# A change to a kernel

A Trainium2 kernel in raw Bass. Each change is traced through the code before it is run; then its result is given, and at the end why.

## The inputs

From the reference program:

~~~python
D_MODEL = 1024
BATCH = 1
SEQ = 256
DEPTH = 2
PLE_DIM = 256
N_MIXERS = 2
D_FF = 2816
FFN_HALF = 0.5
MLA_HEADS = 16
MLA_Q_RANK = 512
MLA_KV_RANK = 256
MLA_NOPE = 64
MLA_ROPE = 32
MLA_V = 64
ROPE_THETA = 10000.0
FOX_HEADS = 16
FOX_HEAD_DIM = 64
Q_BLOCK = 128
EPS = 1e-6
N_MLA_LAYERS = (DEPTH + N_MIXERS - 1) // N_MIXERS
N_FOX_LAYERS = DEPTH // N_MIXERS
DEPTH_2 = 1
BRANCH_W = D_MODEL // 2
POOL_WINDOWS = (2, 4, 8, 16)
N_POOL_GROUPS = len(POOL_WINDOWS)
POOL_GROUP_W = BRANCH_W // N_POOL_GROUPS
DILATED_GROUPS = ((128, 1), (512, 4), (2048, 16))
N_ATT_GROUPS = len(DILATED_GROUPS)
HEAD_DIM = 64
HEADS_PER_GROUP = BRANCH_W // HEAD_DIM
N_ATT_HEADS = N_ATT_GROUPS * HEADS_PER_GROUP
QKV_W = N_ATT_HEADS * HEAD_DIM
NUM_BUCKETS = 32
MAX_DISTANCE = 1024
IN_W = 2 * BRANCH_W + 3 * QKV_W + BRANCH_W + 2 * D_MODEL
RMS_EPS = 1e-6
NEG_INF = -1e30
_drawn_inputs = setup_inputs
def setup_inputs(seed=0):
    out = dict(first_inputs(seed))
    for name, value in second_inputs(seed + 1).items():
        if name != "x":
            out[name + "_2"] = value
    return out
def setup_inputs(seed=0):
    import zlib
    import numpy as np
    out = dict(_drawn_inputs(seed))
    spreads = {}
    factors = {'mla_g_q_lat': 3.292,
     'mla_g_qn': 3.404,
     'mla_g_kn': 3.43,
     'fox_g_qn': 3.068,
     'fox_g_kn': 2.706,
     'norm_gain_2': 3.971,
     'b_gate_2': 28.701,
     'rel_bias_2': 4.641,
     'pool_scale_2': 3.137}
    for name, (base, spread) in spreads.items():
        noise = np.random.default_rng([zlib.crc32(name.encode()), seed]).standard_normal(out[name].shape)
        drawn = base * np.exp(spread * noise) if base else spread * noise
        out[name] = __import__('jax').numpy.asarray(drawn.astype(out[name].dtype))
    for name, factor in factors.items():
        out[name] = (out[name] * factor).astype(out[name].dtype)
    return out
~~~

## The kernel

This version passes the check below. Parts that the changes do not touch are left out, as marked.

~~~python
from contextlib import ExitStack
import numpy as np
import concourse.bass as bass
from concourse import mybir
F32 = mybir.dt.float32
F32R = mybir.dt.float32r
BF16 = mybir.dt.bfloat16
I32 = mybir.dt.int32
ALU = mybir.AluOpType
ACT = mybir.ActivationFunctionType
AX = mybir.AxisListType.X
P = 128
S = 256
NT = S // P
# ... lines 15 to 49 left out
def plan():
# ... lines 51 to 59 left out
    order = [("n0", "norm"), ("f0", "ffn"), ("n1", "norm"), ("mla", "mla"), ("n2", "norm"),
# ... lines 61 to 73 left out
PLAN, NGROUPS = plan()
# ... lines 75 to 80 left out
    before = {"mla": (1, 1, 1, 0), "fox": (0, 0, 0, 3), "b2": (0, 0, 0, 2)}
# ... lines 82 to 100 left out
def build(nc, I, out):
    with ExitStack() as ctx:
        def sem(name):
            return ctx.enter_context(nc.semaphore(name))
# ... lines 105 to 210 left out
        zh = x("zh", [P, DK, S], F32R)
        zl = x("zl", [P, DK, S], F32R)
        gts = x("gts", [P, NT, 2 * D])
        o_g = (2 * 3 * NT * 512 + 2 * DK * S) * 4
        bands = x("bands", [P, 2, 4, S], offset=o_g)
        u = x("u", [P, NT, 512], offset=o_g + 8 * 1024)
        plT = x("plT", [P, 4, S], offset=o_g + 12 * 1024)
        wp = x("wp", [P, 4, P], offset=o_g + 16 * 1024)
        pr2 = x("pr2", [P, 2, 512])
        pT2 = x("pT2", [P, 2, 512])
        win = x("win", [P, 2, 1024])
        prow = pr2[0:1, 0, 0:S]
        o_t = o_g + 16 * 1024 + 4 * P * 4
        yah = x("yah", [P, 4, S], F32R, offset=o_t)
        yal = x("yal", [P, 4, S], F32R, offset=o_t + 4 * S * 4)
        bg = x("bg", [P, 4, 512], offset=o_t + 8 * 1024)
        x = region()
        orev = x("orev", [P, NT, 512])
        otmp = x("otmp", [P, NT, 512])
        cmb = x("cmb", [P, 4, NT * NH2])
        x("gap", [P, 1], offset=12 * 1024 - 32)
        mg = x("mg", [P, NT, D])
        wide = [mg[:, 0, :].rearrange("p (t n) -> p t n", t=NT), mg[:, 1, :].rearrange("p (t n) -> p t n", t=NT),
                otmp[:, :, :]]
        yt = orev[:, :, :].rearrange("p t (k n) -> p (t k) n", k=2)
        fg = x("fg", [P, D])
        top[0] = x_at
        oraw = sb("oraw", [P, G3, H8 // 2, S])
        qT2 = sb("qT2", [P, 512])
        kT2 = sb("kT2", [P, 512])
        top[0] = x_at
        ybh = sb("ybh", [P, 4, S], F32R)
        ybl = sb("ybl", [P, 4, S], F32R)
        s_a = hn[:, 0, :].rearrange("p (t n) -> p t n", t=NT)
        s_b = hn[:, 1, :].rearrange("p (t n) -> p t n", t=NT)
        acc_t = ctx.enter_context(nc.psum_tensor("acc", [P, NT, 2, 512], F32))
        M = ctx.enter_context(nc.psum_tensor("misc", [P, 4, 512], F32))
        scratch = nc.dram_tensor("bias_repeated", (H8, NRUN, RUN, 128), F32, kind="Internal")
        decay_d = nc.dram_tensor("decay_rows", (NT, H, P), F32, kind="Internal")
# ... lines 250 to 256 stand in the diff
        ph_done = sem("ph_done")
        oh_done = sem("oh_done")
        first_hi = sem("first_hi")
        first_lo = sem("first_lo")
        quarter_lo = sem("quarter_lo")
        p_in = sem("p_in")
        raw_in = [sem(f"raw_in{i}") for i in range(RING)]
        piece_in = [sem(f"piece_in{i}") for i in range(DK + 2)]
        piece_hi = sem("piece_hi")
        piece_lo = sem("piece_lo")
        warm_set = sem("warm_set")
        hi_done = sem("hi_done")
        lo_done = sem("lo_done")
        w_used = sem("w_used")
        acc_ready = sem("acc_ready")
        acc_read = [sem(f"acc_read{i}") for i in range(2)]
        m_ready = [sem(f"m_ready{i}") for i in range(4)]
        m_read = [sem(f"m_read{i}") for i in range(4)]
        proj_ready = sem("proj_ready")
        h_added = sem("h_added")
        sq_done = sem("sq_done")
        rstd_done = sem("rstd_done")
        xh_done = sem("xh_done")
        silu_done = sem("silu_done")
        turned_done = sem("turned_done")
        ah_done = sem("ah_done")
        al_done = sem("al_done")
        gate_done = sem("gate_done")
        lat_sq = sem("lat_sq")
        lat_rstd = sem("lat_rstd")
        lh_done = sem("lh_done")
        kv_ready = sem("kv_ready")
        h_half = sem("h_half")
        out_half = sem("out_half")
        sq_half = sem("sq_half")
        early_y = sem("early_y")
        hi_half = sem("hi_half")
        lo_half = sem("lo_half")
# ... lines 295 to 330 left out
        def tile_ready(eng, q, t, g, i=0, di=0):
            if t == 0 or g is None:
                eng.wait_ge(acc_ready, q + 1 + di * i)
            else:
                eng.wait_ge(w_used, g + 1 + 2 * di * i)
# ... lines 336 to 347 left out
        def copy_kv(eng, fill, t, n):
# ... lines 349 to 351 left out
            for dst, part in ((dk, src[:, :, 0:NOPE]), (dv, src[:, :, NOPE:])):
                if eng is nc.scalar:
                    c = nc.scalar.activation(dst, part, ACT.Copy, scale=lrs[:, 1, t:t + 1])
                else:
                    c = nc.vector.tensor_scalar(dst, part, lrs[:, 1, t:t + 1], None, ALU.mult)
            c.then_inc(acc_read[fill % 2], 1)
        @block.sync
        def _(sp):
            def room(g, i=0):
                if g >= RING + 2:
                    sp.wait_ge(lo_done, g - RING - 1 + RING * i)
                elif g >= RING:
                    sp.wait_ge(piece_lo, 4 * (g - RING + 1))
            def fetch(g, parts, i=0):
                room(g, i)
                for dst, src in parts:
                    sp.dma_start(dst, src).then_inc(raw_in[g % RING], 16)
            def tall(g, w, row, col, n=512):
                dst = raw[:, g % RING, 0:4 * n].rearrange("p (k n) -> p k n", k=4)
                src = w[row:row + 512, col:col + n].rearrange("(k p) n -> p k n", p=P)
                fetch(g, [(dst[:, 2 * j:2 * j + 2, :], src[:, 2 * j:2 * j + 2, :]) for j in range(2)])
            def wide(g, w, row, col=0):
                dst = raw[:, g % RING, :].rearrange("p (k n) -> p k n", k=2)
                src = w[row:row + 256, col:col + D].rearrange("(k p) n -> p k n", p=P)
                fetch(g, [(dst[:, j:j + 1, :], src[:, j:j + 1, :]) for j in range(2)])
            def gate_up(g, w, k, c, i=0):
                dst = raw[:, g % RING, :].rearrange("p (k u n) -> p k u n", k=4, u=2)
                fetch(g, [(dst[:, :, j, :], w[512 * k:512 * k + 512, bass.ds(c * 256 + j * FF, 256)]
                           .rearrange("(k p) n -> p k n", p=P)) for j in range(2)], i)
            def ffn(name, w_in, w_out):
                g0 = PLAN[name][0]
                peel = 3 if g0 == 0 else 1
                for c in range(peel):
                    for k in range(2):
                        if g0 or 2 * c + k > 2:
                            gate_up(g0 + 2 * c + k, w_in, k, c)
                            continue
                        for j in range(4):
                            m = 8 * c + 4 * k + j
                            sp.dma_start(raw[:, m // 4, 512 * j:512 * j + 512].rearrange("p (u n) -> p u n", u=2),
# ... lines 392 to 399 stand in the diff
                            gate_up(g0 + 2 * (peel + c) + k, w_in, k, i * 2 + peel + c, i)
# ... lines 401 to 409 stand in the diff
            for k in range(2):
                tall(g + k, I["mla_w_in"][0], 512 * k, QR, LAT - QR)
            for k in range(2):
                tall(g + 2 + k, I["mla_w_in"][0], 512 * k, 0)
            for c in range(2):
                wide(g + MLA_KV[c], I["mla_w_ukv"][0], 0, D * c)
                for n in (2 * c, 2 * c + 1):
                    tall(g + MLA_Q[n], I["mla_w_uq"][0], 0, 4 * DQ * n, 4 * DQ)
            for k in range(4):
                wide(g + 10 + k, I["mla_w_o"][0], 256 * k)
            ffn("f1", I["ffn2_w_in"][0], I["ffn2_w_out"][0])
            def ple(name, i):
                g = PLAN[name][0]
                for k in range(4):
                    wide(g + k, I["ple_w_gate"][i], 256 * k)
                wide(g + 4, I["ple_w_proj"][i], 0)
            ple("p0", 0)
            ffn("f2", I["ffn1_w_in"][1], I["ffn1_w_out"][1])
            g = PLAN["fox"][0]
            for n, c in enumerate(FOX_CHUNKS):
                for k in range(2):
                    tall(g + fox_group(n) + k, I["fox_w_in"][0], 512 * k, 512 * c)
                if n == 0:
                    dst = raw[:, (g + 2) % RING, 0:DK * H].rearrange("p (k n) -> p k n", k=DK)
                    src = I["fox_w_in"][0][:, 3 * D:3 * D + H].rearrange("(k p) n -> p k n", p=P)
                    fetch(g + 2, [(dst[:, 4 * j:4 * j + 4, :], src[:, 4 * j:4 * j + 4, :]) for j in range(2)])
            for k in range(4):
                wide(g + 13 + k, I["fox_w_o"][0], 256 * k)
            ffn("f3", I["ffn2_w_in"][1], I["ffn2_w_out"][1])
            ple("p1", 1)
            g = PLAN["b2"][0]
            for c, (what, j) in enumerate(B2_CHUNKS):
                for k in range(2):
                    tall(g + 2 * c + k, I["w_in_2"][0], 512 * k, B2_COL[what] + 512 * j)
            for n, (w, ks) in enumerate([("w_proj_a_2", 2), ("w_proj_b_2", 2), ("w_out_2", 4)]):
                for k in range(ks):
                    wide(g + 32 + 2 * n + k, I[w][0], 256 * k)
            sp.wait_ge(y_done, 1)
            for n in range(2):
                sp.dma_start(by_position(n), hn[RUN * n:RUN * n + RUN, 0, :]).then_inc(y_out, 16)
            sp.wait_ge(y_done, NT + 1)
            sp.dma_start(by_position(2), hn[0:RUN, 1, :]).then_inc(y_out, 16)
# ... lines 452 to 459 stand in the diff
                q = {1: PLAN["f0"][1] + 12, 2: PLAN["mla"][1] + 11 + H, 3: PLAN["f1"][1] + 12,
                     5: PLAN["f2"][1] + 12, 6: PLAN["fox"][1] + 8, 7: PLAN["f3"][1] + 12,
                     9: PLAN["b2"][1] + B2_OUT + 1}[r]
                eng.wait_ge(acc_read[q % 2], acc_reads(q) - 1 + t)
        def x_cols(x, r, k, t):
            if r == 8:
                x = zh if x is xh else zl
                return x[:, k, :].rearrange("p (a t j) -> p a t j", a=RES, t=NT)[:, :, t, :]
            return x[:, k, t * P:(t + 1) * P]
        def place(r, k, t):
            return (2 * t + k // 4, k % 4) if r in (0, 8) else (2 * t + k % 2, k // 2)
        def turned(r, k, t):
            b, i = place(r, k, t)
            m = M[:, b, i * P:(i + 1) * P]
            return m.rearrange("p (j a) -> p a j", a=RES) if r == 8 else m
        BY_FEATURES = [(t, k) for k in range(DK) for t in range(NT)]
        SMALL = 8
        TURN_AT = {"n1": 4}
        FIRST_SILU = {"f0": 0, "f1": 1, "f2": 2, "f3": 3}
        OH = {"mla": 0, "fox": 2, "b2": 2 + PAIRS}
        @block.tensor
        def _(pe):
            warm = hn[:, 1, 0:320].bitcast(BF16)
            pe.wait_ge(warm_set, 1)
            for _ in range(9):
                pe.matmul(acc(1, 1), warm[:, 0:P], warm[:, P:P + 512], start=True, stop=True)
            def wait_group(g, i=0):
                pe.wait_ge(lo_done, g - 1 + RING * i)
            def open_acc(q, i=0):
                if q >= 2:
                    pe.wait_ge(acc_read[q % 2], acc_reads(q - 2) + 2 * i)
            def open_tile(q, t):
                if q >= 2:
                    pe.wait_ge(acc_read[q % 2], acc_reads(q - 2) - 1 + t)
            def open_m(b, reads):
                if reads:
                    pe.wait_ge(m_read[b], reads)
            def products(dst, hi, lo, rhs_h, rhs_l, first, last):
                pe.matmul(dst, hi, rhs_h, start=first, stop=False)
                pe.matmul(dst, hi, rhs_l, start=False, stop=False)
                return pe.matmul(dst, lo, rhs_h, start=False, stop=last)
            def tall_group(g, q, ah_, al_, k0, kts, n, first, last, x_wait=None):
                s = g % RING
                for k in range(kts):
                    if x_wait:
                        for t in range(NT):
                            x_wait(t, k0 + k)
                    for t in range(NT):
                        mm = products(acc(q, t)[:, 0:n], ah_[:, k0 + k, t * P:(t + 1) * P],
                                      al_[:, k0 + k, t * P:(t + 1) * P],
                                      wh[:, s, k * n:(k + 1) * n], wl[:, s, k * n:(k + 1) * n],
                                      first and k == 0, last and k == kts - 1)
                        if last and t == 0 and k == kts - 1:
# ... lines 513 to 546 left out
            def wide_stage(g0, q, ah_, al_, kts, k_first=0, x_wait=None, between=None, tiled=False,
# ... lines 548 to 552 left out
                for t in range(NT):
# ... lines 554 to 556 left out
                    for j in range(last + 1):
                        if t == 0 and j != by_half:
                            wait_group(g0 + j)
                        wide_tile(g0 + j, q, t, ah_, al_, k_first + 2 * j, j == 0, j == last,
                                  between if t and j == last else None, x_wait)
            def turn(b, cols, src, rows=P, m=ident):
                return pe.transpose(M[0:rows, b, cols], src, m[:, :])
            def turn_rows(name, t, rows=h, opened=None):
# ... lines 565 to 567 left out
                for k in range(DK):
                    o = (k // 2) * P
                    mm = turn(2 * t + k % 2, slice(o, o + P), rows[:, t, k * P:(k + 1) * P])
                    if k >= DK - 2:
                        mm.then_inc(m_ready[2 * t + k % 2], 1)
            def turn_h(name, r):
                def work():
                    rows_ready(pe, r, 0)
                    turn_rows(name, 0)
                return work
            def x_wait(name):
                rd = PLAN[name][3]
                return lambda t, k: pe.wait_ge(m_read[2 * t + k % 2], rd[2 * t + k % 2] + k // 2 + 1)
            def turn_half(name, t, n):
                b = 2 * t + n
                open_m(b, PLAN[name][3][b])
                for k in range(4 * n, 4 * n + 4):
                    o = (k % 4) * P
                    mm = turn(b, slice(o, o + P), h[:, t, k * P:(k + 1) * P])
                mm.then_inc(m_ready[b], 1)
            def ready_by_position(t, k):
                if (t, k) == (0, 2):
                    rows_ready(pe, 8, 1)
                    turn_half("n8", 1, 1)
                b, i = place(8, k, t)
                pe.wait_ge(m_read[b], PLAN["n8"][3][b] + i + 1)
            def first_fill(name, r, g, q, n=512):
                ready = x_wait(name)
                for t in range(NT):
                    open_tile(q, t)
                    for k in range(DK):
                        if t == 0 and k == TURN_AT.get(name, DK - 2):
                            rows_ready(pe, r, 1)
                            turn_rows(name, 1)
                        if t == 0 and k % 4 == 0:
                            wait_group(g + k // 4)
                        ready(t, k)
                        s, c = (g + k // 4) % RING, (k % 4) * n
                        mm = products(acc(q, t)[:, 0:n], xh[:, k, t * P:(t + 1) * P],
                                      xl[:, k, t * P:(t + 1) * P], wh[:, s, c:c + n], wl[:, s, c:c + n],
                                      k == 0, k == DK - 1)
                        if t == 0 and k == DK - 1:
                            mm.then_inc(acc_ready, 1)
# ... lines 611 to 624 stand in the diff
                        b, i = place(0, k, t)
                        pe.wait_ge(m_read[b], i + 1)
                        mm = products(acc(0, t), xh[:, k, t * P:(t + 1) * P], xl[:, k, t * P:(t + 1) * P],
                                      wh[:, k // 4, w], wl[:, k // 4, w], k == 0, k == DK - 1)
                        if t == 0 and k == DK - 1:
                            mm.then_inc(acc_ready, 1)
                    if k % 4 == 3:
                        mm.then_inc(w_used, 1)
            def third_group(t, k):
                if k == 3:
                    wait_group(2)
                else:
                    pe.wait_ge(piece_lo, DK + k + 1)
            def ffn(name, nname, r, after, r_after):
                g0, q0, _, _ = PLAN[name]
                def chunk(c, i=0):
                    q, g = q0 + c, g0 + 2 * c
                    open_acc(q, i)
                    for k in range(2):
                        if g + k == 2:
                            tall_group(2, q, xh, xl, 0, 4, 512, True, False, third_group)
                            continue
                        wait_group(g + k, i)
                        tall_group(g + k, q, xh, xl, 4 * k, 4, 512, k == 0, k == 1)
                peel = 3 if g0 == 0 else 1
                if g0 == 0:
                    opening()
                else:
                    first_fill(nname, r, g0, q0)
                for c in range(1, peel):
                    chunk(c)
                with pe.Fori(0, (FCH - peel) // 2) as i:
                    for c in range(2):
                        chunk(peel + c, i)
                q, g = q0 + FCH, g0 + 2 * FCH
                for c in range(FCH):
                    wait_group(g + c)
                    pe.wait_ge(al_done, FIRST_SILU[name] * FCH + c + 1)
                    if c == 0:
# ... lines 664 to 668 left out
            def heads(ready):
                base = HEADS["mla"][1]
                sq = PLAN["mla"][1] + S_FILL
                def turned(i):
# ... lines 673 to 675 left out
                    for t in range(NT):
                        turn(tb, slice(t * P, (t + 1) * P), qn[:, t, i * DQ:(i + 1) * DQ], DQ)
                    for t in range(NT):
                        mm = turn(tb, slice(S + t * P, S + (t + 1) * P), kn[:, t, i * DQ:(i + 1) * DQ], DQ)
# ... lines 680 to 694 left out
                def probabilities(j):
                    pe.wait_ge(acc_read[(sq + j) % 2], acc_reads(sq + j))
                    open_m(2, base[2] + j)
                    for n in range(3):
                        mm = turn(2, slice(n * P, (n + 1) * P), probs[:, j % 2, n * P:(n + 1) * P])
# ... lines 700 to 782 left out
            def turn_behind(b, blocks):
# ... lines 784 to 786 left out
                for n, (t, k) in enumerate(blocks):
                    mm = turn(b, slice(n * P, n * P + P), hn[:, t, k * P:(k + 1) * P])
# ... lines 789 to 817 left out
            ffn("f0", "n0", 0, "n1", 1)
            g, q, f, r = PLAN["mla"]
            first_fill("n1", 1, g, q, LAT - QR)
            def turn_latents(ks, fill):
                pe.wait_ge(acc_read[fill % 2], acc_reads(fill))
                for k in ks:
                    if k % 2 == 0:
                        open_m(k // 2, r[k // 2])
                    for t in range(NT):
                        o = (k % 2) * S + t * P
                        mm = turn(k // 2, slice(o, o + P), lat[:, t, k * P:(k + 1) * P])
# ... lines 829 to 896 left out
            def ple(name, nname, r, after, r_after):
# ... lines 898 to 912 left out
                for t in range(NT):
                    for n in range(2):
                        open_tile(q + 2 + n, t)
                        for k in range(2):
                            if t + n + k == 3 and after == "n8":
                                pe.wait_ge(h_half, 1)
                                turn_half(after, 0, 0)
                            elif t + n + k == 3:
# ... lines 921 to 929 left out
            def even(i):
                if i < PAIRS:
# ... lines 932 to 934 left out
                    for b, src in enumerate((qf, kf)):
                        open_m(b, hr[b] + 2 * i)
                        for t in range(NT):
                            mm = turn(b, slice(t * P, (t + 1) * P), src[:, t, i * P:(i + 1) * P])
# ... lines 939 to 956 left out
            def odd(i, between=None):
# ... lines 958 to 973 left out
                if 0 <= j < PAIRS:
                    for lane in (1, 0):
                        pe.wait_ge(lane_ready[lane], j + 1)
                        open_m(2 + lane, hr[2 + lane] + (2 - lane) * j)
                        for n in range(3):
                            mm = turn(2 + lane, slice(n * P, (n + 1) * P), prf[:, j % 2, lane, n * P:(n + 1) * P])
# ... lines 980 to 995 left out
            for n in range(1, 6):
                fill = q + fox_fill(n)
                open_acc(fill)
                for k in range(2):
                    w = fox_group(n) + k
                    wait_group(g + w)
                    for half in range(2):
# ... lines 1003 to 1027 left out
                        if (w, half) == (5, 0):
                            open_m(3, r[3] + 2)
                            turn(3, slice(0, P), fl[:, 0, :, :].rearrange("p t h -> p (t h)"), NT * H)\
# ... lines 1031 to 1062 left out
            def even(i):
                if i < NU:
# ... lines 1065 to 1069 left out
                    for b in range(2):
                        open_m(b, r[b] + 2 * i)
                        for m, head in enumerate(heads_):
                            for t in range(NT):
                                o = (2 * m + t) * P
                                mm = turn(b, slice(o, o + P), qkv_of(b, grp, t, head, P))
                        mm.then_inc(m_ready[b], 1)
                if i:
                    j = i - 1
                    for lane in range(2):
                        pe.wait_ge(exp_done, 2 * j + lane + 1)
                        open_m(2 + lane, hr[2 + lane] + (2 - lane) * j)
                        for m in range(4):
                            mm = turn(2 + lane, slice(m * P, m * P + P), pr2[:, lane, m * P:m * P + P])
# ... lines 1084 to 1125 left out
            def turn_shares(j):
                pe.wait_ge(share_wide, j + 1)
                for b in (2 * (j % 2), 2 * (j % 2) + 1):
                    open_m(b, hr[b] + U_FILLS[b] + j // 2)
                    for k in range(2):
                        for t in range(NT):
                            o, c = k * S + t * P, (2 * (b % 2) + k) * P
                            mm = turn(b, slice(o, o + P), wide[j][:, t, c:c + P])
# ... lines 1134 to 1141 left out
            for c in range(len(B2_CHUNKS)):
                open_acc(q + B2_FILL[c])
                if c == 0:
                    pe.wait_ge(h_half, 2)
                    turn_half("n8", 1, 0)
                    rows_ready(pe, 8, 0)
                    turn_half("n8", 0, 1)
# ... lines 1149 to 1200 left out
            def half_tile(g0, fill, t, n, ah_, al_, kts, x_wait=None):
                for k in range(kts):
                    if t + n == 0 and k % 2 == 0:
                        wait_group(g0 + k // 2)
                    if x_wait:
                        x_wait(t, k)
                    s, w = (g0 + k // 2) % RING, slice((k % 2) * D + n * 512, (k % 2) * D + (n + 1) * 512)
# ... lines 1208 to 1240 left out
        def _(act):
            act.dma_start(ident[:, :], I["c_mats"][0]).then_inc(ident_in, 16)
            act.dma_start(gains[:, :], I["gains"]).then_inc(gains_in, 16)
# ... lines 1244 to 1251 left out
                    act.wait_ge(raw_in[2], 32)
                act.activation(wh[:, k // 4, w], raw[:, k // 4, w], ACT.Copy)\
                   .then_inc(piece_hi if k < DK + 3 else hi_done, 1)
            def split(g, i=0):
                s, n = g % RING, columns(g)
                act.wait_ge(raw_in[s], raw_at(g) + 32 * i)
                if g >= RING:
                    act.wait_ge(w_used, g - RING + 1 + RING * i)
                if g == PLAN["fox"][0] + 2:
                    act.activation(forget_weights(g)[:, :, 0, :], raw[:, s, 0:n].rearrange("p (k n) -> p k n", k=DK),
                                   ACT.Copy).then_inc(hi_done, 1)
                    return
                act.activation(wh[:, s, 0:n], raw[:, s, 0:n], ACT.Copy).then_inc(hi_done, 1)
            def split_half(n):
                g = done[0]
                s, w = g % RING, slice(n * GC // 2, (n + 1) * GC // 2)
                act.wait_ge(raw_in[s], raw_at(g))
                act.wait_ge(w_used, g - RING + 1)
                e = act.activation(wh[:, s, w], raw[:, s, w], ACT.Copy)
                if n:
                    e.then_inc(hi_done, 1)
                    done[0] += 1
            def split_to(n):
                for g in range(done[0], min(n, NGROUPS)):
                    split(g)
                done[0] = max(done[0], min(n, NGROUPS))
            def split_halves():
                g = done[0]
                s = g % RING
                act.wait_ge(raw_in[s], raw_at(g))
                act.wait_ge(w_used, g - RING + 1)
                for n in range(2):
                    w = slice(n * GC // 2, (n + 1) * GC // 2)
                    act.activation(wh[:, s, w], raw[:, s, w], ACT.Copy).then_inc((hi_half, hi_done)[n], 1)
                done[0] += 1
            def squares(r, t):
                rows_ready(act, r, t)
                act.activation(hn[:, t, :], h[:, t, :], ACT.Square, accum_out=ssq[:, t:t + 1])\
                   .then_inc(sq_done, 1)
# ... lines 1291 to 1297 stand in the diff
                c = NORM_GAIN[r] + k
                act.activation(x_cols(xh, r, k, t), turned(r, k, t), ACT.Copy,
                               scale=gains[:, c:c + 1]).then_inc(xh_done, 1)
            def norm(name, r, before=None, gate=False):
                if r == 0:
                    for k in range(DK):
                        piece(k)
                        for t in range(NT):
                            round_x(name, 0, t, k)
                    for k in range(DK, DK + 4):
                        piece(k)
                    done[0] += 1
                    for t in range(NT):
                        squares(0, t)
                    return
                for t in range(NT):
                    for k in range(DK):
                        round_x(name, r, t, k)
                    if before and t + 1 < NT:
                        before(t + 1)
                    if gate:
                        continue
                    if r == 1 and t:
                        split_halves()
                        squares(r, 0)
                        split_to(done[0] + 1)
                        squares(r, 1)
                        continue
                    if r != 1 and t == 0:
                        split_to(done[0] + 1)
                    if r > 1:
                        squares(r, t)
            def scaled(r, t):
                act.wait_ge(rstd_done, NT * r + t + 1)
                return rstd[:, t:t + 1]
            def ffn(name, r):
                g0, q0, f0, _ = PLAN[name]
                def silus(c, i=0):
                    q, g = q0 + c, g0 + 2 * c + 1
                    for t in range(NT):
                        tile_ready(act, q, t, g, i, 2)
                        if c == 0:
                            scaled(r, t)
                        act.activation(sg[:, c % 2, t, :], acc(q, t)[:, 0:256], ACT.Silu,
                                       scale=rstd[:, t:t + 1]).then_inc(silu_done, 1)
                def round_a(c):
                    batch = [n for n, (a, b) in enumerate(BATCHES) if a <= c < b][0]
                    act.wait_ge(turned_done, len(BATCHES) * FIRST_SILU[name] + batch + 1)
                    act.activation(ah[:, 2 * c:2 * c + 2, :], aT[:, 2 * c:2 * c + 2, :], ACT.Copy).then_inc(ah_done, 1)
                for c in range(FCH):
                    split_to(g0 + 2 * c + 3)
                    if c >= FCH - EARLY_A:
# ... lines 1350 to 1356 stand in the diff
                    split_to(g0 + 2 * FCH + c + 3)
                    round_a(c + EARLY_A)
                if name in ("f1", "f3"):
                    act.wait_ge(p_in, 16 if name == "f1" else 32)
                    act.activation(ph[:, :, :], p_f[:, :, :], ACT.Copy).then_inc(ph_done, 1)
                split_to(g0 + 3 * FCH + 2)
            act.wait_ge(gains_in, 16)
            act.activation(rs[:, 0, 0:1], gains[:, 0:1], ACT.Copy)
            norm("n0", 0)
            ffn("f0", 0)
            norm("n1", 1)
            g, q, f, r = PLAN["mla"]
            split_to(g + 4)
            for t in range(NT):
                tile_ready(act, q, t, g + 1)
                act.activation(lat[:, t, QR:QR + KVR], acc(q, t)[:, 0:KVR], ACT.Square, scale=scaled(1, t),
                               accum_out=lss[:, 1, t:t + 1]).then_inc(lat_sq, 1)
                act.activation(kpr[:, t, :], acc(q, t)[:, KVR:KVR + ROPE], ACT.Square, scale=rstd[:, t:t + 1],
                               accum_out=kss[:, t:t + 1]).then_inc(lat_sq, 1)
            def round_latents(ks):
                for k in ks:
                    act.wait_ge(m_ready[k // 2], f[k // 2] + 1)
                    c = G_QLAT + k
                    act.activation(lh[:, k, :], M[:, k // 2, (k % 2) * S:(k % 2 + 1) * S], ACT.Copy,
                                   scale=gains[:, c:c + 1]).then_inc(lh_done, 1)
            split_to(g + 5)
            round_latents(range(4, 6))
            split_to(g + 6)
            for t in range(NT):
                tile_ready(act, q + 1, t, g + 3)
                act.activation(lat[:, t, 0:QR], acc(q + 1, t), ACT.Square, scale=rstd[:, t:t + 1],
                               accum_out=lss[:, 0, t:t + 1]).then_inc(lat_sq, 1)
            split_to(g + 7)
            kn4 = kn.rearrange("p t (h d) -> p t h d", d=DQ)
            def keys_values(c, n):
                fill = q + MLA_KV_FILL[c] + n
                tile_ready(act, fill, 0, g + MLA_KV[c])
                act.wait_ge(lat_rstd, 1)
                copy_kv(nc.scalar, fill, 0, 2 * c + n)
# ... lines 1396 to 1477 left out
            def round_behind(b):
# ... lines 1479 to 1481 left out
                elif b == 1:
# ... lines 1483 to 1623 left out
            for c, (what, j) in enumerate(B2_CHUNKS):
                fill = q + B2_FILL[c]
                for k in range(2):
# ... lines 1627 to 1647 left out
                    if k == 1:
                        for t in range(NT):
# ... lines 1650 to 1653 left out
                            elif what in ("a_gate", "b_gp"):
# ... lines 1655 to 1657 left out
                            elif what == "g":
# ... lines 1659 to 1695 left out
        def _(dve):
# ... lines 1697 to 1752 left out
            def rest_x(name, r, t, k, n):
                dve.wait_ge(xh_done, NT * DK * r + n + 1)
                c = NORM_GAIN[r] + k
                dve.scalar_tensor_tensor(x_cols(xl, r, k, t), turned(r, k, t), gains[:, c:c + 1],
                                         x_cols(xh, r, k, t).bitcast(F32),
                                         ALU.mult, ALU.subtract).then_inc(m_read[place(r, k, t)[0]], 1)
# ... lines 1759 to 1766 left out
            def angles_reduced():
# ... lines 1768 to 1790 left out
            def head_constants():
# ... lines 1792 to 1802 left out
            def rope_tables():
# ... lines 1804 to 1830 left out
                        dve.wait_ge(hi_done, done[0] - 1)
                        split_halves()
                        split_to(done[0] + 1)
                    rest(name, r, t)
                if more == 1:
                    split_to(done[0] + more)
            def ffn(name, r, after):
                g0, q0, f0, _ = PLAN[name]
                base = FIRST_SILU[name] * FCH
                def gated(c, i=0):
                    q = q0 + c
                    for t in range(NT):
                        dve.wait_ge(silu_done, NT * (base + c) + t + 1 + 4 * i)
                        w = slice(256 * (c % 3), 256 * (c % 3) + 256)
                        dve.scalar_tensor_tensor(a_n[:, (c // 3) % 2, t, w], acc(q, t)[:, 256:512], rstd[:, t:t + 1],
                                                 sg[:, c % 2, t, :], ALU.mult, ALU.mult)\
                           .then_inc(acc_read[q % 2], 1)
                def turned_blocks(n):
                    batch, first, last = BATCH_PART[n]
                    a, b = BATCHES[batch]
                    if first == 0:
                        dve.wait_ge(acc_read[(q0 + b - 1) % 2], acc_reads(q0 + b - 1))
                    for m in range(first, last):
                        i, o = m % 4, m // 4
                        src = a_n[QUAD * i:QUAD * i + QUAD, batch % 2, :, 0:256 * (b - a)]
                        dst = aT[QUAD * o:QUAD * o + QUAD, 2 * a:2 * b, :]
                        e = dve.transpose(dst.rearrange("p c (t i r) -> p t c i r", t=NT, i=4)[:, :, :, i, :],
                                          src.rearrange("p t (c o r) -> p t c o r", o=4, r=QUAD)[:, :, :, o, :])
                    if last == 16:
                        e.then_inc(turned_done, 1)
                def rest_a(c):
                    dve.wait_ge(ah_done, base + c + 1)
                    dve.tensor_tensor(al[:, 2 * c:2 * c + 2, :], aT[:, 2 * c:2 * c + 2, :],
                                      ah[:, 2 * c:2 * c + 2, :].bitcast(F32), ALU.subtract).then_inc(al_done, 1)
                for c in range(FCH):
                    split_to(g0 + 2 * c + 3)
                    if c >= FCH - EARLY_A:
                        rest_a(c - FCH + EARLY_A)
                    if c in BATCH_PART:
# ... lines 1870 to 1877 stand in the diff
                        turned_blocks(FCH + c)
                    rest_a(c + EARLY_A)
                if name in ("f1", "f3"):
                    dve.wait_ge(ph_done, 1 if name == "f1" else 2)
                    dve.tensor_tensor(pl[:, :, :], p_f[:, :, :], ph[:, :, :].bitcast(F32), ALU.subtract)\
                       .then_inc(pl_done, 1)
                split_to(g0 + 3 * FCH + 2)
                next_norm(after, r + 1, q0 + FCH, g0 + 3 * FCH - 1, 0.5, {"n3": 2, "n7": 2}.get(after, 1))
            dve.memset(hn[:, 1, 0:320], 0.0).then_inc(warm_set, 1)
            dve.wait_ge(gains_in, 16)
            for k in range(DK):
                piece(k)
                for t in range(NT):
                    rest_x("n0", 0, t, k, NT * k + t)
            for k in range(DK, DK + 4):
                piece(k)
            done[0] += 1
            ffn("f0", 0, "n1")
            g, q, f, r = PLAN["mla"]
            split_to(g + 4)
            for t in range(NT):
                dve.wait_ge(lat_sq, 2 * t + 2)
                dve.tensor_scalar(kpe[:, t, :], acc(q, t)[:, KVR:KVR + ROPE], scaled(1, t), None, ALU.mult)
                dve.tensor_scalar(lat[:, t, QR:QR + KVR], acc(q, t)[:, 0:KVR], rstd[:, t:t + 1], None,
                                  ALU.mult).then_inc(acc_read[q % 2], 1)
            def rest_latents(ks):
                for k in ks:
                    if k % 2 == 0:
                        dve.wait_ge(lh_done, (k - 4) % 6 + 2)
                    c = G_QLAT + k
                    e = dve.scalar_tensor_tensor(ll[:, k, :], M[:, k // 2, (k % 2) * S:(k % 2 + 1) * S],
                                                 gains[:, c:c + 1], lh[:, k, :].bitcast(F32),
                                                 ALU.mult, ALU.subtract)
                    if k % 2:
                        e.then_inc(m_read[k // 2], 1)
            def rotate(eng, x1, x2, table, tmp, ln):
                for n, (x, c) in enumerate(((x1, 0), (x2, 1), (x1, 2), (x2, 3))):
                    ln(eng.tensor_tensor(tmp[n], x, table[c], ALU.mult))
                ln(eng.tensor_tensor(x1, tmp[0], tmp[1], ALU.subtract))
                ln(eng.tensor_tensor(x2, tmp[2], tmp[3], ALU.add))
# ... lines 1918 to 2050 left out
            def rest_behind(b):
# ... lines 2052 to 2055 left out
                elif b == 1:
# ... lines 2057 to 2073 left out
            for i in range(6, H + 3):
# ... lines 2075 to 2079 left out
                elif i == 7:
                    sum_queries(1, 1)
                elif i >= 8:
# ... lines 2083 to 2090 left out
            def ple(name, nname, r, after):
                g, q, _, _ = PLAN[name]
                def embed(t, n, between=None):
# ... lines 2094 to 2096 left out
                    elif n == 0:
# ... lines 2098 to 2110 left out
                    elif name == "p1":
# ... lines 2112 to 2152 left out
            def part_at(n):
# ... lines 2154 to 2157 left out
                elif n - 2 in FOX_SPLITS[:-1]:
# ... lines 2159 to 2336 left out
            for c, (what, j) in enumerate(B2_CHUNKS):
                fill = q + B2_FILL[c]
                for k in range(2):
# ... lines 2340 to 2360 left out
                    if k == 1:
                        for t in range(NT):
# ... lines 2363 to 2366 left out
                            elif what == "g":
# ... lines 2368 to 2436 left out
        def _(pool):
# ... lines 2438 to 2453 left out
            pool.dma_start(tri[:, :], I["c_mats"][1]).then_inc(small_in, 16)
            pool.dma_start(causal_f[:, :], I["c_mats"][2]).then_inc(small_in, 16)
            for n in range(2):
                pool.dma_start(hraw[HD * n:HD * n + HD, :], I["head_gains"]).then_inc(small_in, 16)
            pool.dma_start(rgain[:, :, :], bass.AP(I["rope_gains"].tensor, 0, [[0, P], [ROPE, 2], [1, ROPE]]))\
               .then_inc(small_in, 16)
            pool.dma_start(bf[:, :], bass.AP(I["fox_b_f"].tensor, 0, [[0, P], [1, H]])).then_inc(small_in, 16)
            pool.dma_start(freq[:, :], bass.AP(I["c_freq"].tensor, 0, [[0, P], [1, 16]])).then_inc(small_in, 16)
            pool.dma_start(posi[:, :], I["pos"]).then_inc(small_in, 16)
# ... lines 2463 to 2494 left out
            pool.dma_start(p_f[:, :, :], I["p_by_feature"][0].rearrange("(k p) n -> p k n", p=P)).then_inc(p_in, 16)
            for j in range(NRUN):
                pool.dma_start(scratch[:, j, :, :], bass.AP(I["bias_by_offset"].tensor, 128 * j, [[TAB, H8], [0, RUN], [1, 128]]))\
# ... lines 2498 to 2516 left out
            pool.dma_start(p_f[:, :, :], I["p_by_feature"][1].rearrange("(k p) n -> p k n", p=P)).then_inc(p_in, 16)
# ... lines 2518 to 2529 left out
            pool.dma_start(bands[:, :, :, :], I["c_bands"]).then_inc(b2_small, 16)
            pool.dma_start(wp[:, :, :], I["w_pool_2"][0].rearrange("g c d -> c g d")).then_inc(b2_small, 16)
# ... lines 2532 to 2560 left out
            pool.dma_start(bg[:, :, :], bass.AP(I["b_gate_2"].tensor, 0, [[0, P], [512, 4], [1, 512]]))\
                .then_inc(bg_in, 16)
            pool.wait_ge(m_ready[2], HEADS["b2"][0][2] + 2 * NU)
            pool.dma_start(fg[:, :], bass.AP(I["final_gain_2"].tensor, 0, [[0, P], [1, D]])).then_inc(fg_in, 16)
# ... lines 2565 to 2602 left out
def kernel(**inputs):
# ... lines 2604 to 2624 left out
    feed, I = {}, {}
    for name, a in arrays.items():
        feed[f"in_{name}_dram"] = a
        I[name] = nc.dram_tensor(f"in_{name}_dram", a.shape, mybir.dt.from_np(a.dtype), kind="ExternalInput").ap()
    out = nc.dram_tensor("out_0_dram", _OUTS[0][0], F32, kind="ExternalOutput").ap()
    build(nc, I, out)
    r = _run(nc, [feed], core_ids=[0])
    return r.results[0]["out_0_dram"]
~~~

## The check

Each version is built for the chip and then run in the instruction-level simulator with its race detector on. The run must end, and the outputs must be finite and agree with the reference within bounds. A version can fail by a data race, a semaphore race, a deadlock, NaN or inf, wrong values, a read of memory that it has not written, or a refusal by the build. The simulator fills memory that was never written with NaN and refuses most reads of bytes that still belong to an earlier tile. The race detector takes semaphore waits and drains, with what follows from them, as order. Queue order serves between TensorE's matmuls and transposes, except in the row-tile case below; on another engine it does not order a compute instruction's write after an earlier compute instruction's read, whatever the distance. It also counts as data races, when nothing orders them, two engines on one PSUM bank and 32-partition quadrant, reads included; two matmuls from different row tiles of one tiling mode into one bank and quadrant; and two Pool instructions in which different Q7 cores both read or both write the same 16 partitions, the cores being counted from each operand's start partition. A wait on an engine's compute instruction covers its earlier compute instructions. Most reads of SBUF or PSUM bytes last written under another tensor's name are refused, padding included.

## Change 1, to the kernel above

~~~diff
--- before.py
+++ after.py
@@ -250,7 +250,8 @@
         h_d = nc.dram_tensor("h_by_token", (S, D), F32, kind="Internal")
         def acc(q, t):
             return acc_t[:, t, q % 2, :]
-        x_in = [sem(f"x_in{t}") for t in range(NT)]
+        x_in = [sem(f"x_in{n}") for n in range(4)]
+        x_turned = sem("x_turned")
         ident_in = sem("ident_in")
         gains_in = sem("gains_in")
         small_in = sem("small_in")
@@ -392,8 +393,8 @@
                                          w_in[P * (m % DK):P * (m % DK) + P, :]
                                          .rearrange("p (u n) -> p u n", u=2)[:, :, 256 * c:256 * c + 256])\
                                 .then_inc(piece_in[m] if m < DK + 2 else raw_in[2], 16)
-                            if m == 2:
-                                load_x(1)
+                            if m in (1, 3, 5):
+                                load_x(m // 2 + 1)
                 with sp.Fori(0, (FCH - peel) // 2) as i:
                     for c in range(2):
                         for k in range(2):
@@ -401,9 +402,9 @@
                 for c in range(FCH):
                     wide(g0 + 2 * FCH + c, w_out, 256 * c)
             def load_x(n):
-                for t in range(NT):
-                    sp.dma_start(h[:, t, 512 * n:512 * n + 512], I["x"][0, t * P:(t + 1) * P, 512 * n:512 * n + 512])\
-                        .then_inc(x_in[n], 16)
+                sp.dma_start(h[:, :, 256 * n:256 * n + 256],
+                             I["x"][0, :, 256 * n:256 * n + 256].rearrange("(t p) n -> p t n", p=P))\
+                    .then_inc(x_in[n], 16)
             load_x(0)
             ffn("f0", I["ffn1_w_in"][0], I["ffn1_w_out"][0])
             g = PLAN["mla"][0]
@@ -452,8 +453,8 @@
             sp.wait_ge(y_out, 16 * 2 * NT)
         def rows_ready(eng, r, t):
             if r == 0:
-                for n in range(NT):
-                    eng.wait_ge(x_in[n], 32)
+                for n in range(4):
+                    eng.wait_ge(x_in[n], 16)
             elif r in (4, 8):
                 eng.wait_ge(h_added, NT * (r // 4 - 1) + t + 1)
             else:
@@ -611,14 +612,20 @@
                         if t == NT - 1 and k % 4 == 3:
                             mm.then_inc(w_used, 1)
             def opening():
-                pe.wait_ge(x_in[0], 32)
-                for t in range(NT):
-                    turn_half("n0", t, 0)
+                def turn_quarter(n):
+                    pe.wait_ge(x_in[n], 16)
+                    for t in range(NT):
+                        for k in (2 * n, 2 * n + 1):
+                            b, i = place(0, k, t)
+                            mm = turn(b, slice(i * P, (i + 1) * P), h[:, t, k * P:(k + 1) * P])
+                        if n % 2:
+                            mm.then_inc(m_ready[b], 1)
+                    if n % 2 == 0:
+                        mm.then_inc(x_turned, 1)
+                turn_quarter(0)
                 for k in range(DK):
-                    if k == 3:
-                        pe.wait_ge(x_in[1], 32)
-                        for t in range(NT):
-                            turn_half("n0", t, 1)
+                    if k in (1, 3, 5):
+                        turn_quarter(k // 2 + 1)
                     pe.wait_ge(piece_lo, k + 1)
                     w = slice(512 * (k % 4), 512 * (k % 4) + 512)
                     for t in range(NT):
@@ -1291,7 +1298,12 @@
             def round_x(name, r, t, k):
                 f, rd = PLAN[name][2:]
                 b, i = place(r, k, t)
-                if i == 0:
+                if r == 0:
+                    if k % 4 < 2:
+                        act.wait_ge(x_turned, k // 4 + 1)
+                    else:
+                        act.wait_ge(m_ready[b], f[b] + 1)
+                elif i == 0:
                     act.wait_ge(m_ready[b], f[b] + 1)
                 else:
                     act.wait_ge(m_read[b], rd[b] + i)
@@ -1350,7 +1362,7 @@
                         round_a(c - FCH + EARLY_A)
                     split_to(g0 + 2 * c + 4)
                     silus(c)
-                    if g0 == 0 and c == 1:
+                    if g0 == 0 and c == 2:
                         act.wait_ge(angles, 1)
                         act.activation(cs[:, :, :, :], rc[:, :, :, :], ACT.Sin).then_inc(sines, 1)
                 for c in range(FCH - EARLY_A):
@@ -1870,8 +1882,8 @@
                         turned_blocks(c)
                     split_to(g0 + 2 * c + 4)
                     gated(c)
-                    if g0 == 0 and c < 3:
-                        (angles_reduced, head_constants, rope_tables)[c]()
+                    if g0 == 0 and 0 < c < 4:
+                        (angles_reduced, head_constants, rope_tables)[c - 1]()
                 for c in range(FCH - EARLY_A):
                     split_to(g0 + 2 * FCH + c + 3)
                     if FCH + c in BATCH_PART:
~~~

### Trace

**Step 1. Hunks in order.**
1. `x_in` becomes four semaphores; `x_turned` is new.
2. In the SP `ffn`, `load_x` runs at m = 1, 3, 5 with arguments 1, 2, 3.
3. `load_x(n)` is one DMA of `h[:, :, 256n:256n+256]`, adding 16 to `x_in[n]`.
4. `rows_ready` for r = 0 waits four semaphores at 16.
5. PE `opening` transposes quarters into `M`, banks 0-3, and raises `x_turned` or `m_ready`.
6. ACT `round_x` for r = 0 waits `x_turned` or `m_ready[b]`, no longer `m_read[b]`.
7. The ACT `Sin` moves from c = 1 to c = 2.
8. The DVE table work moves from c = 0, 1, 2 to c = 1, 2, 3.

**Step 2. The loads.** Source and destination are both [128, 2, 256], fp32, last dim contiguous. The outermost dim is 128, so both sides match. Four loads cover columns 0-1023 with no overlap. Each semaphore receives one DMA of 16 and every wait asks for 16, the full count, at which the Trainium skill (DMA: Bandwidth & Descriptors) says the data has landed. SP issues x0, pieces 0 and 1, x1, pieces 2 and 3, x2, pieces 4 and 5, x3. m reaches each of 1, 3, 5 once, since later chunks give m ≥ 8. `load_x` is defined before `ffn("f0", ...)` is called, so the name resolves.

**Step 3. Counts in `opening`.** `place(0, k, t)` is (2t + k//4, k%4).
- Quarter 0: k = 0, 1, banks 0 and 2, slots 0 and 1; `x_turned` = 1.
- Quarter 1: k = 2, 3, banks 0 and 2, slots 2 and 3; `m_ready[0]` and `m_ready[2]` +1.
- Quarter 2: k = 4, 5, banks 1 and 3; `x_turned` = 2.
- Quarter 3: k = 6, 7, banks 1 and 3; `m_ready[1]` and `m_ready[3]` +1.

The single `x_turned` increment follows the last transpose of t = 1, and a wait on it covers the earlier ones. `m_ready` totals stay one per bank, as `turn_half` gave. ACT asks for `x_turned` ≥ 1 at k = 0, 1 and ≥ 2 at k = 4, 5. The totals agree.

**Step 4. Can the new interleaving stall?** PE at k = 0 waits `piece_lo` ≥ 1 and `m_read[0]`, `m_read[2]` ≥ 1. ACT needs piece 0 and `x_turned` ≥ 1; DVE needs `xh_done`. Both are fed before PE waits. At k = 1 PE issues quarter 1 once x1 is in, and quarter 1 precedes the k = 2 reads that need `m_ready`. At k = 3 quarter 2 comes before k = 4, and at k = 5 quarter 3 comes before k = 6. No cycle appears.

**Step 5. Which waits left ACT?** For i ≠ 0 the old line was `act.wait_ge(m_read[b], rd[b] + i)`, still printed in the `else`. `m_read[b]` is raised by DVE's `rest_x`, whose `turned(r, k, t)` operand reads the same bank as ACT. So ACT could read slot i only after DVE had finished slot i-1 there. For r = 0 the wait is gone. What else orders these reads?

ACT's stream in `norm("n0", 0)`:
- piece(0), round (k0,t0) bank 0, round (k0,t1) bank 2, piece(1), round (k1,t0) bank 0, with `x_turned` ≥ 1 already met.

DVE's stream:
- piece(0), rest (k0,t0) bank 0 after `xh_done` ≥ 1, rest (k0,t1) bank 2 after `xh_done` ≥ 2.

Consider ACT's read of bank 0 slot 1 for (k1,t0) against DVE's read of bank 0 slot 0 for (k0,t0). DVE waits only for ACT's first round, so it does not follow ACT's third. ACT waits for `x_turned` ≥ 1, raised by PE at the end of quarter 0, before any DVE read. Neither read precedes the other through a semaphore. The bytes differ, but the bank and all four quadrants are shared. The Trainium skill (PSUM) states that a ScalarE read with a VectorE read on one bank and quadrant collides even at disjoint columns.

**Step 6. Could `piece` close it?** The opening lines of ACT's `piece` are left out. Its printed tail writes `wh` and raises `piece_hi`, which is the high half that DVE's low half follows. The printed part has no wait on DVE. A second pair that does not rest on that gap alone is worth tracing: PE against the readers.

**Step 7. PE's writes of quarter 1.** `turn_quarter(1)` runs at k = 1, before `pe.wait_ge(piece_lo, 2)`. Its only own wait is `x_in[1]` ≥ 16. What PE already holds is `piece_lo` ≥ 1 and `m_read[0]`, `m_read[2]` ≥ 1, that is the k = 0 reads. The transposes then write bank 0 slots 2 and 3. DVE's rest (k1,t0) reads bank 0 slot 1 and raises `m_read[0]` to 2; ACT's round (k1,t0) reads the same slot before it.

Is either read held until quarter 1 ends? ACT's wait for k = 1 is `x_turned` ≥ 1, already met by quarter 0. DVE's is `xh_done` ≥ 3. PE waits for `m_read[0]` ≥ 2 only after quarter 1, in the k = 1 products. So a PE write and ACT and DVE reads of bank 0 stand unordered, and likewise in bank 2. This needs no view into `piece`: a wait there on piece data would not name PE's quarter 1, and PE's `opening` is printed whole. The old code transposed all of slots 0-3 of a bank before one `m_ready`, so no reader shared a bank with PE's write.

**Step 8. Later quarters.** Quarter 2 first writes banks 1 and 3, which nobody reads yet. Quarter 3 at k = 5 writes banks 1 and 3 after only `m_read[1]`, `m_read[3]` ≥ 1 (k = 4), while k = 5 is read under `x_turned` ≥ 2. This is the same fault. At k = 3 and 7 ACT's `m_ready` wait is already met at k = 2 and 6, so ACT's slot 3 is also free against DVE's slot 2.

**Step 9. Table work.** DVE runs `angles_reduced` after gated(1); ACT's `Sin` waits `angles` ≥ 1 after silus(2). DVE's gated(2) needs only silus(2), which precedes the `Sin`. `rope_tables` comes after gated(3), which follows ACT's silus(3) and so the `Sin`. No cycle shows. The function bodies are left out.

**Step 10. Weighing.** Counts, shapes and progress close. Two kinds of bank conflict remain, present on the first trips on any timing because no semaphore chain orders the pairs: PE's quarter 1 against the k = 1 reads, and ACT against DVE in one bank. Values would probably be right, since the slots are disjoint. The forecast is that the race detector reports a PSUM bank conflict in the first norm.

Verdict before the run: it fails with a data race (chance of passing: 3 in 100).

### Result

The version failed with a data race.

~~~text
PsumBankConflict: PSUM bank conflict (core 0): DVE READ(misc) and the earlier Activation READ(misc) both use PSUM bank 4, partitions 0-31, and nothing orders them: the earlier instruction is Activation instruction #8 and engine DVE is only synchronized with Activation instructions through #5.
Prior Instruction I-6471 : ACT Activation wait:S[x_turned]>=1 out=[dt.float32r@xh_54_set+256:[[2048, 128], [1, 128]]] in=[dt.float32@misc_set+128:[[2048, 128], [1, 128]], 0, dt.float32@gains_61_set+1:[[82, 128], [1, 1]], 0] func=ActivationFunctionType.Copy  update:S[xh_done]++1
Current Instruction I-8328 : DVE TensorScalarPtr wait:S[xh_done]>=1 out=[dt.float32r@xl_55_set:[[2048, 128], [1, 128]]] in=[dt.float32@misc_set:[[2048, 128], [1, 128]], dt.float32@gains_61_set:[[82, 128], [1, 1]], dt.float32@xh_54_set:[[2048, 128], [1, 128]]] op0=AluOpType.mult reverse0=False op1=AluOpType.subtract reverse1=False apply_transpose=False is_tensor_scalar_addr=False is_scalar_tensor_tensor=True is_tensor_tensor_scan=False negate_second_output=False  update:S[m_read0]++1
~~~

## Trying a fix

Step 5 found this: I-6471 reads `misc_set+128` (slot 1) under `x_turned>=1`, I-8328 reads slot 0 of PSUM bank 4. Step 7's PE conflict shares the cause: quarters split banks. One bank per quarter, with `m_ready` and `m_read` waits restored, cures both.

~~~diff
--- before.py
+++ after.py
@@ -252,5 +252,4 @@
             return acc_t[:, t, q % 2, :]
         x_in = [sem(f"x_in{n}") for n in range(4)]
-        x_turned = sem("x_turned")
         ident_in = sem("ident_in")
         gains_in = sem("gains_in")
@@ -469,5 +468,7 @@
             return x[:, k, t * P:(t + 1) * P]
         def place(r, k, t):
-            return (2 * t + k // 4, k % 4) if r in (0, 8) else (2 * t + k % 2, k // 2)
+            if r == 0:
+                return k // 2, 2 * (k % 2) + t
+            return (2 * t + k // 4, k % 4) if r == 8 else (2 * t + k % 2, k // 2)
         def turned(r, k, t):
             b, i = place(r, k, t)
@@ -619,8 +620,5 @@
                             b, i = place(0, k, t)
                             mm = turn(b, slice(i * P, (i + 1) * P), h[:, t, k * P:(k + 1) * P])
-                        if n % 2:
-                            mm.then_inc(m_ready[b], 1)
-                    if n % 2 == 0:
-                        mm.then_inc(x_turned, 1)
+                    mm.then_inc(m_ready[b], 1)
                 turn_quarter(0)
                 for k in range(DK):
@@ -1299,10 +1297,5 @@
                 f, rd = PLAN[name][2:]
                 b, i = place(r, k, t)
-                if r == 0:
-                    if k % 4 < 2:
-                        act.wait_ge(x_turned, k // 4 + 1)
-                    else:
-                        act.wait_ge(m_ready[b], f[b] + 1)
-                elif i == 0:
+                if i == 0:
                     act.wait_ge(m_ready[b], f[b] + 1)
                 else:
~~~

Quarter n fills only bank n before its single `m_ready`; ACT and DVE then alternate through slots 0 to 3, in the order of their k, t loops. Each bank still totals one `m_ready` and four `m_read`, and no wait cycle appears. The remaining risk is the moved table work: buffers in left-out lines may share space with something live at c = 3, or a left-out line may rely on the old layout. A pass is likelier. Chance of passing: 83 in 100.

The patched version passed the check.

The run confirms that nothing unordered is left on these banks; the patched version was not run on a chip. It cures the fault. "shares the cause: quarters split banks" is too broad: shared banks explain PE's pairs, while the ACT and DVE pair came from the dropped `m_read` wait. Given up, within a quarter, is the overlap of ACT's read for one t with DVE's for the other; reads on either side of a quarter's end are in different banks and may still overlap. The moved table work passed only with the rest.

## Why change 1 failed

The deciding rule is in the Trainium skill's PSUM page: ScalarE and VectorE reads of one bank and quadrant collide, even at disjoint columns. Before the change, `act.wait_ge(m_read[b], rd[b] + i)` kept the two readers apart, and one `m_ready` after all four slots kept PE's writes away from them. On trn2 overlapping reads raise `PSUM_COLLISION` and mostly return wrong data, so a chip is exposed too (this kernel not run there).

The trace in hindsight. Step 5 decided it and named the kind of pair that was reported: ACT's slot 1 read against DVE's slot 0 read. Its semaphore counts recompute correctly, as do those of steps 3, 7 and 8.

Step 10 has one false reason for the chip: "Values would probably be right, since the slots are disjoint". The PSUM page measured wrong data for colliding reads at disjoint columns too.

Step 6 left open whether the unprinted part of ACT's `piece` waits on DVE; the message settles that nothing orders this pair. The PE-write conflicts of steps 7 and 8 are not the reported pair and were not run alone, but follow from printed lines. The patched version has neither them nor the slot 3 against slot 2 case.

To carry over. When a change to a PSUM hand-over replaces a wait on the other reader's semaphore with one on the producer's, check every pair of engines on that bank and quadrant, reads against reads included. When one bank is filled in parts, check also that the later fill and the reads of the earlier part are ordered: either the fill waits for those readers, or they wait for the fill.
